# A change to a kernel

A Trainium2 kernel in Tile. Each change is traced through the code before it is run; then its result is given, and at the end why.

## The inputs

From the reference program:

~~~python
D_MODEL = 1024
BATCH = 1
SEQ = 1024
DEPTH = 1
MIX_WIDTH = D_MODEL
HEAD_DIM = 64
N_HEADS = (MIX_WIDTH // 2) // HEAD_DIM
N_KV_HEADS = 2
ATTN_WIDTH = N_HEADS * HEAD_DIM
KV_WIDTH = N_KV_HEADS * HEAD_DIM
CONV_CH = MIX_WIDTH - ATTN_WIDTH
CONV_GROUPS = CONV_CH // HEAD_DIM
CONV_W = 31
IN_WIDTH = ATTN_WIDTH + 2 * KV_WIDTH + 2 * CONV_CH
Q_BLOCK = 128
GRID_W = 64
ROPE_THETA = 10000.0
ROPE_AXIS_DIM = HEAD_DIM // 2
N_KEYS = 128
N_EXPERTS = N_KEYS * N_KEYS
PEER_HEADS = 8
PEER_DQ = 256
PEER_TOPK = 16
TOKEN_CHUNK = 128
EPS = 1e-6
kernel_name = "hybrid_conv_gqa_peer_encoder"
_drawn_inputs = setup_inputs
def setup_inputs(seed: int = 0) -> dict:
    key = jax.random.key(seed)
    ks = jax.random.split(key, 16)
    f32 = jnp.float32
    nrm = lambda k, shp, sc: jax.random.normal(k, shp, f32) * sc
    return {
        "x": nrm(ks[0], (BATCH, SEQ, D_MODEL), 1.0),
        "norm1_g": 1.0 + nrm(ks[1], (D_MODEL,), 0.02),
        "w_in": nrm(ks[2], (D_MODEL, IN_WIDTH), D_MODEL ** -0.5),
        "q_norm_g": 1.0 + nrm(ks[3], (HEAD_DIM,), 0.02),
        "k_norm_g": 1.0 + nrm(ks[4], (HEAD_DIM,), 0.02),
        "conv_dw": nrm(ks[5], (CONV_W, 1, CONV_CH), CONV_W ** -0.5),
        "conv_b": nrm(ks[6], (CONV_CH,), 0.01),
        "conv_ln_g": 1.0 + nrm(ks[7], (CONV_CH,), 0.02),
        "conv_ln_b": nrm(ks[8], (CONV_CH,), 0.01),
        "w_out": nrm(ks[9], (MIX_WIDTH, D_MODEL), MIX_WIDTH ** -0.5),
        "norm2_g": 1.0 + nrm(ks[10], (D_MODEL,), 0.02),
        "peer_wq": nrm(ks[11], (D_MODEL, PEER_HEADS * PEER_DQ), D_MODEL ** -0.5),
        "peer_keys": nrm(ks[12], (2, N_KEYS, PEER_DQ // 2), (PEER_DQ // 2) ** -0.5),
        "peer_u": nrm(ks[13], (N_EXPERTS, D_MODEL), D_MODEL ** -0.5),
        "peer_v": nrm(ks[14], (N_EXPERTS, D_MODEL), 0.3),
        "final_g": 1.0 + nrm(ks[15], (D_MODEL,), 0.02),
    }
def setup_inputs(seed=0):
    import zlib
    import numpy as np
    out = dict(_drawn_inputs(seed))
    spreads = {}
    factors = {'norm1_g': 3.265,
     'q_norm_g': 8.0,
     'k_norm_g': 8.0,
     'conv_b': 14.269,
     'conv_ln_g': 11.79,
     'conv_ln_b': 23.676,
     'norm2_g': 9.994,
     'final_g': 8.215}
    for name, (base, spread) in spreads.items():
        noise = np.random.default_rng([zlib.crc32(name.encode()), seed]).standard_normal(out[name].shape)
        drawn = base * np.exp(spread * noise) if base else spread * noise
        out[name] = __import__('jax').numpy.asarray(drawn.astype(out[name].dtype))
    for name, factor in factors.items():
        out[name] = (out[name] * factor).astype(out[name].dtype)
    return out
~~~

## The kernel

This version passes the check below. Parts that the changes do not touch are left out, as marked.

~~~python
from contextlib import ExitStack
import numpy as np
import concourse.bass as bass
import concourse.tile as tile
from concourse import mybir
import concourse._compat as _compat
def _warn_once_fixed(msg, *args, **kwargs):
    kwargs.pop("level", None)
_compat.warn_once_per_call_stack = _warn_once_fixed
_compat.log.warn_once_per_call_stack = _warn_once_fixed
try:
    import concourse.bass as _b
# ... lines 13 to 22 left out
AX = mybir.AxisListType
# ... lines 24 to 26 left out
P = 128
D = 1024
T = 1024
NT = T // P
DC = D // P
NH = 8
HD = 64
# ... lines 34 to 65 left out
def peer_block(tc, I, out, dbg=None):
    nc = tc.nc
    ctx = ExitStack()
    V, A, G, PE, SY = nc.vector, nc.scalar, nc.gpsimd, nc.tensor, nc.sync
    def f(ap):
        return ap.bitcast(F32)
    def bc(ap, n, axis):
        s = list(ap.shape)
        return ap.unsqueeze(axis).to_broadcast(s[:axis] + [n] + s[axis:])
# ... lines 75 to 77 left out
    def chain(*gens):
        for g_ in gens:
            yield from g_
    const = ctx.enter_context(tc.tile_pool(name="const", bufs=1))
    small = ctx.enter_context(tc.tile_pool(name="small", bufs=4))
# ... lines 83 to 89 left out
    def rpow(dst, src, n, scale):
        m = small.tile([P, 16], F32, name="rp")
        G.tensor_scalar(m[:, :n], src, scale, EPS, op0=ALU.mult, op1=ALU.add)
        G.tensor_tensor(dst, m[:, :n], mhalf[:, :n], op=ALU.pow)
    def rms_scale(src, junk):
        ss = small.tile([P, 1], F32, name="ss")
        A.activation(junk, src, AF.Square, accum_out=ss[:])
        rs = small.tile([P, 1], F32, name="rs")
        rpow(rs[:], ss[:], 1, 1.0 / D)
        return rs
    def split(hi, lo, src, hi_eng=A, lo_eng=V):
        if hi_eng is A:
# ... lines 102 to 109 left out
    with ExitStack() as fr:
# ... lines 111 to 122 left out
        def taps_v(c, n=T):
            V.tensor_scalar(y[c][:, :n], hp[c][:, 0:n], cw[:, c, 0:1], cvec[:, 0, c:c + 1], op0=ALU.mult, op1=ALU.add)
            yield
            for w in range(1, CW):
                V.scalar_tensor_tensor(y[c][:, :n], hp[c][:, w:w + n], cw[:, c, w:w + 1], y[c][:, :n],
                                       op0=ALU.mult, op1=ALU.add)
                if n == T or w % 2 == 0:
                    yield
        def taps_p(c, h0=0):
            A.activation(y[c][:, h0:], hp[c][:, h0:T], AF.Identity, bias=cvec[:, 0, c:c + 1], scale=cw[:, c, 0:1])
            yield
            for w in range(1, CW):
                for o in range(h0, T, 512):
                    m = cm_.tile([P, 512], F32, name="cm", tag="cm", bufs=2)
                    A.activation(m[:], hp[c][:, w + o:w + o + 512], AF.Copy, scale=cw[:, c, w:w + 1])
                    G.tensor_tensor(y[c][:, o:o + 512], y[c][:, o:o + 512], m[:], op=ALU.add)
                    yield
        class Steps:
            def __init__(self):
                self.q = []
            def add(self, gen):
                self.q.append(gen)
            def adv(self, n):
                while n > 0 and self.q:
                    if next(self.q[0], "end") == "end":
                        self.q.pop(0)
                    else:
                        n -= 1
        ct_v, ct_p = Steps(), Steps()
        with ExitStack() as st:
            a_ = st.enter_context(tc.tile_pool(name="A", bufs=1))
            ps = st.enter_context(tc.tile_pool(name="psA", bufs=2, space=PSUM))
# ... lines 155 to 177 left out
            ol = dict(i=0)
# ... lines 179 to 187 left out
            def prep_b(t):
                h = raws.pop(("x", t))
# ... lines 190 to 198 left out
            def wsplit_ag(b, lo_eng=V):
                raw = raws.pop(("ag", b))
# ... lines 201 to 204 left out
            def wsplit_q(kind, j, lo_eng):
                raw = raws.pop((kind, j))
# ... lines 207 to 221 left out
            def ag_mul(c, th):
                pa, sg = PA.pop((c, th))
# ... lines 224 to 251 left out
            def norm1(t, src, nh, tag):
                sq = a_.tile([P, nh * HD], F32, name="sq", tag=tag, bufs=RH if tag == "h" else 3)
                A.activation(sq[:], src, AF.Square)
                ss = small.tile([P, 10], F32, name="ss10")
                V.tensor_reduce(ss[:, :nh], sq[:].rearrange("p (h d) -> p h d", d=HD), axis=AX.X, op=ALU.add)
                rs10 = small.tile([P, 10], F32, name="rs10")
                rpow(rs10[:, :nh], ss[:, :nh], nh, 1.0 / HD)
                NQ[t, nh] = rs10
            def norm2(t, src, nh, tag, dst):
                rs10 = NQ.pop((t, nh))
# ... lines 262 to 271 left out
                G.tensor_tensor(dst, n[:], t2[:], op=ALU.add)
# ... lines 273 to 276 left out
            def k2(t):
                kr = a_.tile([P, 2, HD], F32, name="kr", tag="kr", bufs=3)
                norm2(t, PK.pop(t)[:, 0:128], 2, "nk", kr[:])
                KR[t] = kr
            def k3(t):
                kr = KR.pop(t)
# ... lines 283 to 292 left out
            def q2(t):
                norm2(t, PQ.pop(t)[:], 8, "h", Q[:, t, :].rearrange("p (h d) -> p h d", d=HD))
                RP.pop(t)
# ... lines 296 to 321 left out
            ag_sg(3, 0)
            prep_a(6)
            prep_b(5)
            prep_a(7)
            prep_b(6)
            prep_b(7)
            ag_mul(3, 0)
            V.tensor_scalar(gq[:, 0:2, :], gq[:, 0:2, :], HD ** -0.5, None, op0=ALU.mult)
            ag_mm(3, 1, 1)
            wsplit_ag(4, G)
            ag_mm(3, 1, 0)
            ag_sg(3, 1)
            wsplit_ag(0, G)
            ag_mul(3, 1)
            WAG.pop(3), WAG.pop(7)
            ct_v.add(taps_v(3))
            for c in (0, 1):
                for th in range(2):
                    for k in (1, 0):
                        ag_mm(c, th, k)
                        if c == 0 and th == 1:
                            wsplit_ag(1 + 4 * k)
                        if c == 1 and th == 0:
                            wsplit_q("kv", 1 - k, (V, G)[k])
                        if c == 1 and th == 1:
                            wsplit_q("q", 1 - k, (V, G)[k])
                        ct_v.adv(1)
                        if k == 0:
                            ag_sg(c, th)
                            ag_mul(c, th)
                        ct_v.adv(CV1 - 1)
                        ct_p.adv(CP1 - th)
                WAG.pop(c), WAG.pop(c + 4)
                (ct_p if c == 0 else ct_v).add((taps_p if c == 0 else taps_v)(c))
            def kew(t):
                rope_w(t, 2)
                k1(t)
                k2(t)
                RP.pop(t)
            def qew(t):
                rope_w(t, 0)
                q1(t)
                ct_v.adv(CV2)
                q2(t)
                ct_p.adv(CP2)
            rope_ld(0)
            for t in range(NT):
                kv_mm(t)
                if t > 0:
                    kew(t - 1)
                if t < NT - 1:
                    rope_ld(t + 1)
                if t > 2:
                    k3(t - 3)
                if t == 1:
                    wsplit_q("q", 2, V)
                if t == 4:
                    wsplit_q("q", 3, V)
            for t in range(NT):
                q_mm(t)
                if t == 0:
                    kew(NT - 1)
                    k3(NT - 3)
                if t == 1:
                    k3(NT - 2)
                    k3(NT - 1)
                rope_ld(t)
                if t == 2:
                    wsplit_ag(6, V)
                if t == 4:
                    wsplit_ag(2, V)
                if t > 0:
                    qew(t - 1)
            for th in range(2):
                for k in (1, 0):
                    ag_mm(2, th, k)
                    if th == 0 and k == 1:
                        qew(NT - 1)
                    if k == 0:
                        ag_sg(2, th)
# ... lines 402 to 409 stand in the diff
        xp = ctx.enter_context(tc.tile_pool(name="xp", bufs=1, side=RIGHT))
        X = xp.tile([P, NT, D], F32, name="X")
        with ExitStack() as st:
            b_ = st.enter_context(tc.tile_pool(name="B", bufs=1))
            ps = st.enter_context(tc.tile_pool(name="psB", bufs=1, space=PSUM))
            st.enter_context(tc.manual_schedule())
            alt = dict(on=False)
            def side_bank(name):
                return ps.tile([P, 512], F32, name=name, tag="x", bufs=1)
            def layernorm_steps():
                avg = b_.tile([P, P], F32, name="avg")
                V.memset(avg[:], 1.0 / 512)
                vv = small.tile([P, NT], F32, name="vv")
                for th in range(2):
                    s_ = slice(th * 512, th * 512 + 512)
                    yield "p"
                    pm = side_bank("pm")
                    for c in range(NCT):
                        PE.matmul(pm[:], avg[:], y[c][:, s_], start=c == 0, stop=c == NCT - 1)
                    sqs = []
                    for c in range(NCT):
                        yield "c" if c % 2 == 0 else "q"
                        V.tensor_tensor(y[c][:, s_], y[c][:, s_], pm[:], op=ALU.subtract)
# ... lines 433 to 438 stand in the diff
                        for c in range(NCT):
                            PE.matmul(pv[:, 2 * t4:2 * t4 + 2], sqs[c][:, t4 * P:(t4 + 1) * P], ones[:, 0:2],
# ... lines 441 to 446 stand in the diff
                    s_ = slice(th * 512, th * 512 + 512)
                    yield "c"
                    dgs = []
                    for t4 in range(4):
                        dg = b_.tile([P, P], F32, name="dg", tag="dg", bufs=4)
                        V.tensor_scalar(dg[:], ident[:], rv[:, th * 4 + t4:th * 4 + t4 + 1], None, op0=ALU.mult)
                        dgs.append(dg)
                    yield "p"
                    pr = side_bank("pr")
                    for t4 in range(4):
                        PE.matmul(pr[:, t4 * P:(t4 + 1) * P], ones[:], dgs[t4][:], start=True, stop=True)
# ... lines 458 to 463 stand in the diff
                    for c in range(NCT):
                        A.activation(y[c][:, s_], y[c][:, s_], AF.Silu, bias=cvec[:, 2, c:c + 1], scale=cvec[:, 1, c:c + 1])
            WO = {}
            def wo_load(c):
                raw = b_.tile([P, D], F32, name="woraw", tag="woraw", bufs=1)
                SY.dma_start(raw[:], I["w_out"][c])
                WO[c] = raw
            def wo_split(c, hl, lo_eng=G):
                split(hl[0], hl[1], WO[c][:], lo_eng=lo_eng)
                WO[c] = hl
            def outproj(t, src):
                mT = [b_.tile([P, 4, P], F32R, name=f"mT{p}", tag=f"mT{p}", bufs=2) for p in range(2)]
                if src is None:
                    c0 = 4
                    for c in range(NCT):
                        if c % 2 == 0:
                            yield "q"
                        split(mT[0][:, c, :], mT[1][:, c, :], y[c][:, t * P:(t + 1) * P])
                else:
                    c0 = 0
                    yield "p"
                    pt = ps.tile([P, 4, P], F32, name="pmT", tag="x", bufs=1)
                    for j in range(4):
                        PE.transpose(pt[:, j, :], src[:, j * P:(j + 1) * P], ident[:])
                    yield "c"
                    split(mT[0][:], mT[1][:], pt[:])
                def mms(po, n0, cs):
                    for c in cs:
                        mm3(po, mT[0][:, c, :], mT[1][:, c, :], WO[c0 + c][0][:, n0:n0 + 512], WO[c0 + c][1][:, n0:n0 + 512],
                            c == 0, c == 3)
                if alt["on"]:
                    yield "p"
                    po = ps.tile([P, D], F32, name="pwo", tag="S", bufs=2)
                    mms(po[:, 0:512], 0, range(4))
                    mms(po[:, 512:], 512, range(4))
                    yield "c"
                    V.tensor_tensor(X[:, t, :], X[:, t, :], po[:], op=ALU.add)
                    return
                for n0 in (0, 512):
                    yield "p"
                    po = ps.tile([P, 512], F32, name="pwo", tag="x", bufs=1)
                    mms(po[:], n0, (0, 1))
                    yield "p"
                    mms(po[:], n0, (2, 3))
                    yield "c"
# ... lines 509 to 514 stand in the diff
                    if c < 6:
                        wo_split(c, [cv.tile([P, D], F32R, name=f"wo{c}{p}", tag="hp", bufs=4)[:] for p in range(2)])
                    else:
                        wo_split(c, [PT[p][:, c - 6].rearrange("p a b -> p (a b)") for p in range(2)], lo_eng=V)
            units = [(t, h) for t in range(NT) for h in range(NH)]
            NU = len(units)
# ... lines 521 to 537 stand in the diff
                A.copy(qd[:], bc(Q[:, t, h * HD:(h + 4) * HD].rearrange("p (h d) -> p h d", d=HD), 2, 2))
                QD[g] = qd
            def qt_make(g):
                qd = QD.pop(g)
                pt = ps.tile([P, 4, P], F32, name="ptq", tag="pt", bufs=2)
                for j in range(4):
                    PE.transpose(pt[:, j, :], qd[:, j].rearrange("p a b -> p (a b)"), ident[:])
                qh = b_.tile([P, 4, P], F32R, name="qh", tag="qh", bufs=2)
                ql = b_.tile([P, 4, P], F32R, name="ql", tag="ql", bufs=2)
                split(qh[:], ql[:], pt[:])
                qT[g] = (qh, ql)
            def s_mm(u):
                t, h = units[u]
                kv = h // (NH // 2)
                qh, ql = qT[u // 4]
                S = ps.tile([P, T], F32, name="S", tag="S", bufs=2)
                for n0 in (0, 512):
# ... lines 555 to 567 stand in the diff
            PT = [b_.tile([P, 4, NT, P], F32R, name=f"PT{p}") for p in range(2)]
            def p_tr(u):
                Pm = Pm_.pop(u)
                for q4 in range(2):
                    pt = ps.tile([P, 4, P], F32, name="ptP", tag="pt", bufs=2)
                    for j in range(4):
                        PE.transpose(pt[:, j, :], Pm[:, (q4 * 4 + j) * P:(q4 * 4 + j + 1) * P], ident[:])
                    split(PT[0][:, u % 4, q4 * 4:q4 * 4 + 4, :], PT[1][:, u % 4, q4 * 4:q4 * 4 + 4, :], pt[:])
            OT = {}
            def pv(u):
                t, h = units[u]
                kv = h // (NH // 2)
                op = ps.tile([P, 2 * P + P], F32, name="ot", tag="op", bufs=1)
                ot = op[:, :2 * P].rearrange("p (a q) -> p a q", a=2)
                for kt in range(NT):
                    for p in range(2):
                        PE.matmul(ot, VV[:, kt, kv].rearrange("p a d -> p (a d)"), PT[p][:, u % 4:u % 4 + 2, kt, :],
                                  start=kt == 0 and p == 0, stop=kt == NT - 1 and p == 1)
                os_ = b_.tile([P, 2, P], F32, name="os", tag="os", bufs=2)
                A.copy(os_[:], ot)
                OT[u] = (op, os_)
            def pfold(u):
                t, h = units[u]
                op, os_ = OT.pop(u)
                if h == 0:
                    mo_[t] = b_.tile([P, NH, HD], F32, name="mo", tag="mo", bufs=2)
                fo = op[:, 2 * P:].rearrange("p (h d) -> p h d", d=HD)
                for j in range(2):
                    PE.matmul(fo[:, j, :], os_[:, j, :], fold[:], start=True, stop=True)
                rz = small.tile([P, 2], F32, name="rz")
                V.reciprocal(rz[:], sums_[t][:, h:h + 2])
                V.tensor_tensor(mo_[t][:, h:h + 2, :], fo, bc(rz[:], HD, 2), op=ALU.mult)
                if h == NH - 2:
                    mo = mo_.pop(t)
                    if dbg is not None and "att" in dbg:
                        SY.dma_start(dbg["att"][t], mo[:].rearrange("p a b -> p (a b)"))
                    pend.append(outproj(t, mo[:].rearrange("p a b -> p (a b)")))
            wo_load(0)
            for t in range(NT):
                SY.dma_start(X[:, t, :], I["x"][t * P:(t + 1) * P, :])
            qd_copy(0)
# ... lines 609 to 620 stand in the diff
                if u + 2 < NU:
                    s_mm(u + 2)
                if u % 4 == 1 and 4 * g < NU and (u + 3) // 4 == g:
                    qt_make(g)
                if u % 2 == 0 and 0 < u <= NU:
                    pv(u - 2)
                slot("p")
                if u % 2 == 1 and 1 < u <= NU + 1:
# ... lines 629 to 635 stand in the diff
                        wo_load(u + 1)
                ct_v.adv(1)
                if not ct_v.q and not ct_p.q and not side["started"]:
                    side["started"] = True
                    convq += [layernorm_steps(), wo_conv((4, 5))]
                slot("q")
            alt["on"] = True
            ct_v.adv(1000)
            ct_p.adv(1000)
# ... lines 645 to 651 stand in the diff
                for c in range(NCT):
                    SY.dma_start(dbg["y"][c], y[c][:])
    if dbg is not None and "x2" in dbg:
        SY.dma_start(dbg["x2"].rearrange("(t p) d -> p t d", p=P), X[:])
    if dbg is not None and dbg.get("stop") == "front":
        for t in range(NT):
            SY.dma_start(out[t * P:(t + 1) * P, :], X[:, t, :])
        ctx.close()
        return
    ND = NT - NG
    TD = ND * P
    SD = dram.tile([NT, P, 2 * PH, NK], F32, name="SD")
    GD = dram.tile([max(TD // TB, 1), P, NK, TB], F32, name="GD")
    HDm = dram.tile([K0, P, TD], F32, name="HDm")
    HND = dram.tile([max(NG, 1), P, D], F32, name="HND")
    gp = ctx.enter_context(tc.tile_pool(name="gp", bufs=1))
    h_ = ExitStack()
    hp_ = h_.enter_context(tc.tile_pool(name="hnp", bufs=1))
    HN = [hp_.tile([P, DC, TD], F32R, name=f"HN{p}") for p in range(2)]
    u_ = ExitStack()
    tk = u_.enter_context(tc.tile_pool(name="tk", bufs=1))
    up = u_.enter_context(tc.tile_pool(name="up", bufs=1))
    psu = u_.enter_context(tc.tile_pool(name="psU", bufs=1, space=PSUM))
    ge, gg = {}, {}
    iota = tk.tile([P, NK], F32, name="iota")
    SY.dma_start(iota[:], I["iota"])
    keys = up.tile([P, 2, NK], F32, name="keys")
    SY.dma_start(keys[:], I["keysT"])
    HG = [up.tile([P, DC, NG * P], F32R, name=f"HG{p}") for p in range(2)] if NG else None
    def hnorm(t, wp, g2):
        h = wp.tile([P, D], F32, name="hn", tag="hn", bufs=2)
        rs = rms_scale(X[:, t, :], h[:])
        V.scalar_tensor_tensor(h[:], X[:, t, :], rs[:], g2[:], op0=ALU.mult, op1=ALU.mult)
        if t < NG:
            A.dma_start(HND[t], h[:])
        if dbg is not None and "hn" in dbg:
            SY.dma_start(dbg["hn"][t * P:(t + 1) * P, :], h[:])
        dst, o = (HG, t * P) if t < NG else (HN, (t - NG) * P)
        for q4 in range(2):
            pt = psu.tile([P, 4, P], F32, name="ptH", tag="g", bufs=2)
            for j in range(4):
                PE.transpose(pt[:, j, :], h[:, (q4 * 4 + j) * P:(q4 * 4 + j + 1) * P], ident[:])
            split(dst[0][:, q4 * 4:q4 * 4 + 4, o:o + P], dst[1][:, q4 * 4:q4 * 4 + 4, o:o + P], pt[:])
    with tc.tile_pool(name="wp", bufs=1) as wp:
        g2 = wp.tile([P, D], F32, name="g2")
        SY.dma_start(g2[:], row("norm2_g"))
        for t in (*range(NG, NT), *range(NG)):
            hnorm(t, wp, g2)
    gb = u_.enter_context(tc.tile_pool(name="gb", bufs=1))
    cuts = [(a, b) for a, b in (((0, 3), (3, ND - 3)) if ND in (5, 6) else [(a, min(4, ND - a)) for a in range(0, ND, 4)])]
    groups = [(HN, a, NG + a, b) for a, b in cuts] + ([(HG, 0, 0, NG)] if NG else [])
    blocks = [(g, blk) for g in groups for blk in range(2 * PH)]
    wst = {}
    def wload(b):
        if b < len(blocks):
            raw = up.tile([P, DC, P], F32, name="wqr", tag="raw", bufs=2)
            SY.dma_start(raw[:], I["peer_wq"][blocks[b][1]])
            wst["raw", b] = raw
    def wsplit(b):
        if b < len(blocks):
            hi = up.tile([P, DC, P], F32R, name="wqh", tag="uh", bufs=2)
            lo = up.tile([P, DC, P], F32R, name="wql", tag="ul", bufs=2)
            split(hi[:], lo[:], wst.pop(("raw", b))[:], lo_eng=G)
            wst["w", b] = (hi, lo)
    def wmat(b):
        (src, o, t0, n), blk = blocks[b]
        N = n * P
        hi, lo = wst.pop(("w", b))
        pq = psu.tile([P, 2, 512], F32, name="pqT", tag="h", bufs=2)
        for dc in range(DC):
            mm3(pq[:, 0, :N], hi[:, dc, :], lo[:, dc, :], src[0][:, dc, o * P:o * P + N],
                src[1][:, dc, o * P:o * P + N], dc == 0, dc == DC - 1)
        wst["pq", b] = pq
    def wevac(b):
        if 0 <= b < len(blocks):
            N = blocks[b][0][3] * P
            qt = up.tile([P, 512], F32, name="qt", tag="qt", bufs=2)
            A.copy(qt[:, :N], wst.pop(("pq", b))[:, 0, :N])
            wst["qt", b] = qt
    def wscore(b):
        if 0 <= b < len(blocks):
            (src, o, t0, n), blk = blocks[b]
            qt = wst.pop(("qt", b))
# ... lines 735 to 738 left out
    def wstore(b):
        if 0 <= b < len(blocks):
            (src, o, t0, n), blk = blocks[b]
            so = up.tile([P, 4, NK], F32, name="so", tag="so", bufs=1)
            A.copy(so[:, :n, :], wst.pop(("sp", b))[:, :n, :])
# ... lines 744 to 756 left out
    def topk1(t, hd):
# ... lines 758 to 761 left out
        s_ = SS.pop((t, hd))
        for half in range(2):
            top16(s_[:, half, :], NK, v[:, half, hd, :], ix[:, half, hd, :])
    def topk2(t):
        v, ix = VI.pop(t)
# ... lines 767 to 771 left out
        for (dst, src) in ((cs, v), (ci, xf)):
            o = 0
            a = 0
            while a < KK:
                b = a
                while b < KK and NB[b] == NB[a]:
                    b += 1
                na, nb = b - a, NB[a]
                G.tensor_tensor(dst[:, :, o:o + na * nb].rearrange("p h (a b) -> p h a b", a=na),
                                bc(src[:, 0, :, a:b], nb, 3), bc(src[:, 1, :, 0:nb], na, 2), op=ALU.add)
                o += na * nb
                a = b
        yield 0.4
        tv = tk.tile([P, PH, KK], F32, name="tv", tag="tv", bufs=1)
        pi = tk.tile([P, PH, KK], U32, name="pi", tag="pi", bufs=1)
        for hd in range(PH):
            top16(cs[:, hd, :], NCAND, tv[:, hd, :], pi[:, hd, :])
            if hd % 2:
                yield 1.2
# ... lines 791 to 804 left out
        yield 0.4
        for hd in range(PH):
            eq = eqs.pop(hd)
            V.scalar_tensor_tensor(eq[:], eq[:], 0.0, bc(ci[:, hd, :], KK, 1), op0=ALU.is_equal, op1=ALU.mult)
            V.tensor_reduce(e[:, hd, :], eq[:], axis=AX.X, op=ALU.add)
            diff(hd + 2)
            yield 1.8
        z = small.tile([P, PH], F32, name="z")
        V.tensor_reduce(z[:], d[:], axis=AX.X, op=ALU.add)
        rz = small.tile([P, PH], F32, name="rz2")
        V.reciprocal(rz[:], z[:])
        pool = gp if t < NG else tk
        g = pool.tile([P, PH * KK], F32, name=f"g{t}" if t < NG else "g", **({} if t < NG else dict(tag="g", bufs=1)))
        V.tensor_tensor(g[:].rearrange("p (h k) -> p h k", h=PH), d[:], bc(rz[:], KK, 2), op=ALU.mult)
        ei = pool.tile([P, PH * KK], I32, name=f"ei{t}" if t < NG else "ei", **({} if t < NG else dict(tag="ei", bufs=1)))
        V.tensor_copy(ei[:], e[:].rearrange("p h k -> p (h k)"))
        if dbg is not None and "e" in dbg:
# ... lines 822 to 838 left out
        yield 1.4
# ... lines 840 to 851 left out
    def gmat(g):
        o1, o2 = onehot.pop(g)
# ... lines 854 to 857 left out
    def gevac(g):
        pg = gps.pop(g)
# ... lines 860 to 864 left out
        if q == TB // 4 - 1:
            for k in range(2):
                A.dma_start(GD[b, :, k * 64:k * 64 + 64, :], gblk[b][k][:])
            gblk.pop(b)
    class Gather:
# ... lines 870 to 874 left out
        def issue(self):
            ph, t, k = self.seq[self.ni]
            r = rp.tile([P, D], F32, name="rows", tag="rows", bufs=NROW)
            G.indirect_dma_start(out=r[:], out_offset=None, in_=I["peer_v" if ph else "peer_u"],
                                 in_offset=bass.IndirectOffsetOnAxis(ap=ge[t][:, k:k + 1], axis=0))
            self.rows[self.ni] = r
            self.ni += 1
        def adv(self, n=1):
            for _ in range(n):
                if self.nc >= len(self.seq):
                    return
                while self.ni < len(self.seq) and self.ni < self.nc + NROW:
                    self.issue()
                ph, t, k = self.seq[self.nc]
                r = self.rows.pop(self.nc)
# ... lines 890 to 903 left out
                else:
                    V.scalar_tensor_tensor(X[:, t, :], r[:], self.aa[t][:, k:k + 1], X[:, t, :], op0=ALU.mult, op1=ALU.add)
# ... lines 906 to 915 left out
    def usplit(i, pool):
        raw = RAW.pop(("u", i))
# ... lines 918 to 921 left out
    def useg(i, hps, d0, d1):
# ... lines 923 to 928 left out
        if d1 == DC:
            UW.pop(i)
# ... lines 931 to 935 left out
    tilesA = list(range(NG, NG + ND_A))
    tilesB = list(range(NG + ND_A, NT))
# ... lines 938 to 943 left out
    ks = dict(i=0, gen=None, sl=0, b=0, credit=0.0)
    ones_ = [k for k in klist if k[0] == "1"]
    def kprefetch():
        n1 = sum(1 for k in klist[:ks["i"]] if k[0] == "1")
        while ks["sl"] < len(ones_) and ks["sl"] < n1 + 2 and (ks["b"] >= ones_[ks["sl"]][3] or ks["b"] >= len(blocks) + 4):
            sload(*ones_[ks["sl"]][1:3])
            ks["sl"] += 1
    def kstep():
        if ks["gen"] is not None:
            c = next(ks["gen"], None)
            if c is not None:
                return c
            ks["gen"] = None
# ... lines 957 to 970 left out
        ks["gen"] = topk2(k[1])
        return kstep()
    def kadv(us):
        ks["credit"] = min(ks["credit"] + us, 6.0)
        while ks["credit"] > 0:
            c = kstep()
            if c is None:
                return
            ks["credit"] -= c
    gs_ = dict(g=0)
# ... lines 981 to 999 left out
    with tc.manual_schedule():
# ... lines 1001 to 1019 left out
        ust = dict(i=0, seg=0, hps=None, prev=None)
# ... lines 1021 to 1023 left out
        def ustep():
# ... lines 1025 to 1031 left out
            if sg == 1 and ust["prev"] is not None:
# ... lines 1033 to 1044 left out
        while gs_["g"] < NGRP or gps or ust["i"] < K0:
# ... lines 1046 to 1054 left out
        while True:
            ks["credit"] = 1.0
            if kstep() is None:
                break
    u_.close()
    rp = ctx.enter_context(tc.tile_pool(name="rp", bufs=1, side=RIGHT))
    with ExitStack() as vs:
        vp = vs.enter_context(tc.tile_pool(name="vp", bufs=1))
        psv = vs.enter_context(tc.tile_pool(name="psV", bufs=1, space=PSUM))
        def final(t):
            o = rp.tile([P, D], F32, name="o", tag="rows", bufs=NROW)
            rs = rms_scale(X[:, t, :], o[:])
            V.scalar_tensor_tensor(o[:], X[:, t, :], rs[:], gf[:], op0=ALU.mult, op1=ALU.mult)
# ... lines 1068 to 1086 left out
        def vsplit(i):
            raw = RAW.pop(("v", i))
# ... lines 1089 to 1097 left out
        def amake(i, mid=lambda: None):
            ho = HO.pop(i)
# ... lines 1100 to 1118 left out
        def rotate(w, i):
            t, n = rot[w]
            todo = list(range(last[w] + 1, i + 1))
# ... lines 1122 to 1129 left out
            V.tensor_tensor(X[:, NG + t, n:n + 512], X[:, NG + t, n:n + 512], pr[:], op=ALU.add)
# ... lines 1131 to 1137 left out
        for i in range(NK):
# ... lines 1139 to 1145 left out
            if nx in HP:
                HO[nx] = gelu_(HP.pop(nx), vp)
# ... lines 1148 to 1171 left out
            CH.pop(i - WIN, None)
# ... lines 1173 to 1177 left out
        for j, (t, n) in enumerate(pers):
            V.tensor_tensor(X[:, NG + t, n:n + 512], X[:, NG + t, n:n + 512], acc[j][:], op=ALU.add)
# ... lines 1180 to 1185 left out
def host_arrays(inputs):
# ... lines 1187 to 1198 left out
    r["conv_vec"] = c(np.stack([i[n].reshape(NCT, P).T for n in ("conv_b", "conv_ln_g", "conv_ln_b")], axis=1))
# ... lines 1200 to 1214 left out
    S = np.concatenate([-sn, sn], -1).reshape(T, HD)
    r["rope"] = c(np.stack([C, S], axis=1).reshape(NT, P, 2, HD))
# ... lines 1217 to 1228 left out
~~~

## The check

Each version is built for the chip and then run in the instruction-level simulator with its race detector on. The run must end, and the outputs must be finite and agree with the reference within bounds. A version can fail by a data race, a semaphore race, a deadlock, NaN or inf, wrong values, a read of memory that it has not written, or a refusal by the build. The simulator fills memory that was never written with NaN and refuses most reads of bytes that still belong to an earlier tile. Tile gives a tile its slot at its first write; tiles of one tag take their slots in the order in which the code first writes them, while other ready work may be reordered; a deadlock over slots is found when the kernel is built. The race detector takes semaphore waits and drains, with what follows from them, as order. Queue order serves between TensorE's matmuls and transposes, except in the row-tile case below; on another engine it does not order a compute instruction's write after an earlier compute instruction's read, whatever the distance. It also counts as data races, when nothing orders them, two engines on one PSUM bank and 32-partition quadrant, reads included; two matmuls from different row tiles of one tiling mode into one bank and quadrant; and two Pool instructions in which different Q7 cores both read or both write the same 16 partitions, the cores being counted from each operand's start partition. A wait on an engine's compute instruction covers its earlier compute instructions. Most reads of SBUF or PSUM bytes last written under another tensor's name are refused, padding included.

## Change 1, to the kernel above

~~~diff
--- before.py
+++ after.py
@@ -402,8 +402,7 @@
                         ag_mul(2, th)
                     ct_v.adv(CV3)
                     ct_p.adv(CP3)
-            ct_v.add(taps_v(2, 512))
-            ct_p.add(taps_p(2, 512))
+            ct_v.add(taps_v(2))
         if dbg is not None and "hp" in dbg:
             for c in range(NCT):
                 SY.dma_start(dbg["hp"][c], hp[c][:])
@@ -433,6 +432,7 @@
                         q_ = cv.tile([P, 512], F32, name="csq", tag="hp", bufs=4)
                         A.activation(q_[:], y[c][:, s_], AF.Square)
                         sqs.append(q_)
+                    yield "x"
                     yield "p"
                     pv = side_bank("pv")
                     for t4 in range(4):
@@ -441,6 +441,7 @@
                                       start=c == 0, stop=c == NCT - 1)
                     yield "c"
                     V.tensor_copy(vv[:, th * 4:th * 4 + 4], pv[:, 0:8].rearrange("p (a b) -> p a b", b=2)[:, :, 0])
+                    yield "x"
                 rv = small.tile([P, NT], F32, name="rv")
                 rpow(rv[:], vv[:], NT, 1.0 / 512)
                 for th in range(2):
@@ -458,6 +459,7 @@
                     for c in range(NCT):
                         yield "c" if c % 2 == 0 else "q"
                         V.tensor_tensor(y[c][:, s_], y[c][:, s_], pr[:], op=ALU.mult)
+                    yield "x"
                 for th in range(2):
                     s_ = slice(th * 512, th * 512 + 512)
                     yield "c"
@@ -509,6 +511,7 @@
                     V.tensor_tensor(X[:, t, n0:n0 + 512], X[:, t, n0:n0 + 512], po[:], op=ALU.add)
             def wo_conv(cs):
                 for c in cs:
+                    yield "x"
                     yield "q"
                     wo_load(c)
                     yield "q"
@@ -521,17 +524,24 @@
             QD, qT, Pm_, mo_, sums_, S_ = {}, {}, {}, {}, {}, {}
             pend = []
             convq = []
-            side = dict(gen=None, need=None, started=False)
+            side = dict(it=None, started=False)
             def slot(s):
-                if side["gen"] is None:
+                it = side["it"]
+                if it is None:
                     if not pend and not convq:
                         return
-                    side["gen"] = (pend or convq).pop(0)
-                    side["need"] = next(side["gen"])
-                if side["need"] == s:
-                    side["need"] = next(side["gen"], None)
-                    if side["need"] is None:
-                        side["gen"] = None
+                    it = (pend or convq).pop(0)
+                    if not isinstance(it, list):
+                        it = [it, next(it)]
+                if it[1] == "x":
+                    if pend:
+                        convq.insert(0, it)
+                        it = [pend[0], next(pend.pop(0))]
+                    else:
+                        it[1] = next(it[0], None)
+                if it[1] == s:
+                    it[1] = next(it[0], None)
+                side["it"] = it if it[1] is not None else None
             def qd_copy(g):
                 t, h = units[4 * g]
                 qd = b_.tile([P, 4, 2, HD], F32, name="qd", tag="qd", bufs=1)
@@ -555,13 +565,17 @@
                     PE.matmul(S[:, n0:n0 + 512], qh[:, h % 4, :], KP[:, kv, n0:n0 + 512], start=True, stop=False)
                     PE.matmul(S[:, n0:n0 + 512], ql[:, h % 4, :], KP[:, kv, n0:n0 + 512], start=False, stop=True)
                 S_[u] = S
+            MX = {}
+            def s_max(u):
+                mx = small.tile([P, 1], F32, name="mx")
+                V.tensor_reduce(mx[:], S_[u][:], axis=AX.X, op=ALU.max, negate=True)
+                MX[u] = mx
             def s_exp(u):
                 t, h = units[u]
                 S = S_.pop(u)
                 if h == 0:
                     sums_[t] = small.tile([P, NH], F32, name="sums")
-                mx = small.tile([P, 1], F32, name="mx")
-                V.tensor_reduce(mx[:], S[:], axis=AX.X, op=ALU.max, negate=True)
+                mx = MX.pop(u)
                 Pm = b_.tile([P, T], F32, name="Pm", tag="Pm", bufs=2)
                 A.activation(Pm[:], S[:], AF.Exp, bias=mx[:], accum_out=sums_[t][:, h:h + 1])
                 Pm_[u] = Pm
@@ -609,12 +623,15 @@
             qt_make(0)
             s_mm(0)
             s_mm(1)
+            s_max(0)
             s_exp(0)
-            s_exp(1)
+            s_max(1)
             for u in range(NU + 4):
                 slot("c")
                 if u < NU:
                     p_tr(u)
+                if u + 1 < NU:
+                    s_exp(u + 1)
                 g = (u + 4) // 4
                 if u % 4 == 0 and 4 * g < NU:
                     qd_copy(g)
@@ -629,7 +646,7 @@
                     pfold(u - 3)
                 ct_p.adv(AP1)
                 if u + 2 < NU:
-                    s_exp(u + 2)
+                    s_max(u + 2)
                 if u < 4:
                     wo_split(u, [b_.tile([P, D], F32R, name=f"wo{u}{p}", tag="wo", bufs=8)[:] for p in range(2)])
                     if u + 1 < 4:
@@ -645,7 +662,7 @@
             if not side["started"]:
                 convq += [layernorm_steps(), wo_conv((4, 5))]
             convq += [wo_conv((6, 7))] + [outproj(t, None) for t in range(NT)]
-            while side["gen"] is not None or pend or convq:
+            while side["it"] is not None or pend or convq:
                 for s in "cpq":
                     slot(s)
             if dbg is not None and "y" in dbg:
~~~

### Trace

1. The diff, hunk by hunk.
   - Front: `taps_v(2, 512)` and `taps_p(2, 512)` become `taps_v(2)`. Touches y[2], hp[2], and the cm tag by one user fewer.
   - `layernorm_steps`: `yield "x"` before the pv bank, after the vv copy, and after the pr multiplies. PSUM tag "x", tag "hp" (csq), vv, rv.
   - `wo_conv`: `yield "x"` at the head of each c. Tags woraw and hp.
   - `slot`: state becomes `side["it"]`, a list [generator, need], with preemption at "x".
   - `s_exp` is split; `s_max` holds mx in `MX`. Tags mx, S, Pm, sums.
   - Prologue and loop: s_max(u+2) stands where s_exp(u+2) was; s_exp(u+1) comes after p_tr(u).
   - The drain loop tests `side["it"]`.

2. Coverage of y[2]. Before, the V half wrote columns 0 to 511 and `taps_p(2, 512)` wrote 512 to 1023. With n=T, the first instruction writes `y[c][:, :n]` = 0:1024 from `hp[c][:, 0:n]`, and taps w=1..CW-1 read `hp[c][:, w:w + n]`, ending at 1024+30 = 1054 for w=30. Does hp reach 1054? Its allocation is left out, but the old taps_p at o=512 read `w + o : w + o + 512`, also 30+512+512 = 1054, on the same hp[2]. The same bytes are read, so the range is covered. Engine legality: V with per-partition scalars from cw and cvec, all fp32, the shape that taps_v(3) has. The arithmetic is the same sum of 31 products. No column is missed.

3. Does anything read y before the taps finish? Layernorm starts in the loop only under `not ct_v.q and not ct_p.q`. Steps.adv pops a generator only when it returns "end", so an empty queue means every tap has been issued. taps_v(2) now takes 31 yields rather than 16, so it may end later. If it outlasts the 68 trips, `ct_v.adv(1000)` runs first and `if not side["started"]` then adds layernorm. Both paths are ordered in the code, and Tile derives the waits from y's accesses.

4. Slots of S (bufs=2). Prologue: s_mm(0), s_mm(1), s_max(0), s_exp(0), s_max(1).
   - u=0: p_tr(0) pops Pm 0; s_exp(1) pops S 1 and MX 1; s_mm(2) needs the slot of S 0, whose last reader s_exp(0) is earlier in the code; s_max(2).
   - u=1: p_tr(1), s_exp(2), s_mm(3) takes S 1's slot, last read by s_exp(1); s_max(3).
   - u=30: p_tr(30), s_exp(31), s_mm(32) takes S 30's slot, read by s_exp(30) in trip 29; s_max(32).
   - u=62: s_exp(63); 64 is not below NU, so no s_mm or s_max. u=63: p_tr(63), no s_exp(64).
   Every release precedes its next first write, so no slot cycle forms under manual_schedule. No KeyError: MX[u] is set one trip earlier each time.

5. Pm (bufs=2): s_exp(u+1) writes the slot of Pm u-1, whose reader p_tr(u-1) came in trip u-1. Closed. mx (small, bufs=4): at most two are live. sums: the tile for t is first written by s_exp(8t), in trip 8t-1, and last read by pfold(8t+6) in trip 8t+9. At trip 8t+7 tile t+1 begins; two live out of four. pfold(u-3) reads columns h and h+1 of units u-3 and u-2, whose exps ran in trips u-4 and u-3. Written before read.

6. Could the split of max and exp produce a PSUM collision? V reads S(u+2) at the end of trip u; A reads S(u+1) at the head of the same trip. S takes two banks per slot, so they are different banks. On one S, `A.activation(... bias=mx[:])` reads what V wrote after its whole read, so the exp waits for the reduce. The PE write of S(u+2) into S(u)'s slot waits for A's s_exp(u), which in turn waited for V. The Trainium skill counts any two engines on one bank and quadrant as a collision; this chain orders all three.

7. The new `slot`. A fresh generator gives [gen, next(gen)]. For layernorm the need is "p"; for wo_conv it is "x"; for outproj(t, src) "p". At "x" with pend empty, next advances: wo_conv gives "q", layernorm gives "p" or "c", or at the end of its first loop runs the rv code and gives "c". No two "x" follow each other, so a single advance suffices. At the end of a generator it[1] is None and side["it"] clears.
   With pend filled: `convq.insert(0, it)` and `[pend[0], next(pend.pop(0))]`. Python evaluates pend[0] first, then pops that same object, so the list pairs a generator with its own need. When it finishes, `(pend or convq).pop(0)` returns the list, the isinstance test leaves it whole, and it is still at "x". Nothing is lost or run twice.

8. What is live at each "x", given that tag "x" has one bank? Before pv: all four subtracts reading pm have been issued, so pmT or pwo can take the bank. After the vv copy: pv's reader is issued. After the pr multiplies: pr's four readers are issued. In wo_conv: no bank, and woraw was consumed by wo_split of the previous c. csq tiles stay live (hp, 4 of 4), but outproj takes no slot of tag hp. dg tiles were already read by the pr matmuls. No interrupting tile needs a slot whose holder's reader lies later in the code.

9. Is convq order kept? The interrupted item returns to index 0, so layernorm, wo_conv(4,5), wo_conv(6,7), outproj(t, None) stay in sequence; WO[4..7] and normalised y precede the readers. outproj(t, None) never yields "x". wo_conv((6,7)) writes PT only after the loop, where pv(62) came in trip 64. If an attention outproj interrupts it in the drain, that one reads WO[0..3], and with alt on uses tag "S", free after s_exp(63).

10. mo (bufs=2): mo(t+2) is first written at pfold of unit 8(t+2), trip 8t+19; mo(t) is queued at trip 8t+9. Its transposes need the next "p" slot once the side item reaches an "x" or ends. The longest stretch without "x" is p,c,q,c,q, about three trips, or one outproj of about six. So transposes are issued well before trip 8t+19. The preemption shortens this wait; no cycle.

11. Accumulations X[:, t, :] commute apart from rounding and each is one V instruction with tracked dependencies. SBUF: no new tiles, mx keeps its tag, cm loses users. The drain loop steps "c","p","q" and handles "x" inside any of them, so it ends.

12. Weighing: no fault was reached. The riskiest new access is the "x" bank and csq tiles held across a preemption, the bank closed by the yields standing after the last reader of pm, pv and pr, the csq tiles by outproj taking no slot of tag hp. Next is s_exp(u+1) reading MX one trip late, closed by `mx = MX.pop(u)` and the S slot order of step 4. The forecast is that the version runs to the end with the right values.

Verdict before the run: it passes the check (chance of passing: 93 in 100).

### Result

The version passed the check.

## Why change 1 passed

A near version deadlocked:

~~~text
DeadlockException: Deadlock detected!
Tile woraw_4765 (needed by I-4766, InstDMACopy from kernel.py::468) is waiting for a slot of tag 'woraw' (without tag= or offset=, a tile's tag is its name) of pool 'B' (bufs=1); all of that tag's slots are held by woraw_4759.
Tile mo_4484 (needed by I-4489, InstTensorTensor from kernel.py::602) is waiting for a slot of tag 'mo' (without tag= or offset=, a tile's tag is its name) of pool 'B' (bufs=2); all of that tag's slots are held by mo_3748, mo_4116.
Tile ot_4514 (needed by I-4515, InstMatmult from kernel.py::587) is waiting for a slot of tag 'op' of pool 'psB' (bufs=1); all of that tag's slots are held by ot_4428.
[cut]
~~~

From that version to this one (the hunks that bear on the fault; 2 others are left out):

~~~diff
--- before.py
+++ after.py
@@ -433,4 +433,5 @@
                         A.activation(q_[:], y[c][:, s_], AF.Square)
                         sqs.append(q_)
+                    yield "x"
                     yield "p"
                     pv = side_bank("pv")
@@ -441,4 +442,5 @@
                     yield "c"
                     V.tensor_copy(vv[:, th * 4:th * 4 + 4], pv[:, 0:8].rearrange("p (a b) -> p a b", b=2)[:, :, 0])
+                    yield "x"
                 rv = small.tile([P, NT], F32, name="rv")
                 rpow(rv[:], vv[:], NT, 1.0 / 512)
@@ -458,4 +460,5 @@
                         yield "c" if c % 2 == 0 else "q"
                         V.tensor_tensor(y[c][:, s_], y[c][:, s_], pr[:], op=ALU.mult)
+                    yield "x"
                 for th in range(2):
                     s_ = slice(th * 512, th * 512 + 512)
@@ -521,15 +525,22 @@
             pend = []
             convq = []
-            side = dict(gen=None, need=None, started=False)
+            side = dict(it=None, started=False)
             def slot(s):
-                if side["gen"] is None:
+                it = side["it"]
+                if it is None:
                     if not pend and not convq:
                         return
-                    side["gen"] = (pend or convq).pop(0)
-                    side["need"] = next(side["gen"])
-                if side["need"] == s:
-                    side["need"] = next(side["gen"], None)
-                    if side["need"] is None:
-                        side["gen"] = None
+                    it = (pend or convq).pop(0)
+                    if not isinstance(it, list):
+                        it = [it, next(it)]
+                if it[1] == "x":
+                    if pend:
+                        convq.insert(0, it)
+                        it = [pend[0], next(pend.pop(0))]
+                    else:
+                        it[1] = next(it[0], None)
+                if it[1] == s:
+                    it[1] = next(it[0], None)
+                side["it"] = it if it[1] is not None else None
             def qd_copy(g):
                 t, h = units[4 * g]
~~~

The easiest break was tag `mo` (bufs=2). `pfold(8t+6)` queues the outproj of `mo(t)` in trip 8t+9, and `pfold(8(t+2))` first writes `mo(t+2)` in trip 8t+19. The outproj's `PE.transpose` calls, which read `mo(t)`, must be written in the code before that.

Without the `yield "x"` points, `slot` keeps one generator until it ends. Layernorm's needs are p,c,q,c,q,p,c twice, then c,p,c,q,c,q twice, then c,c: about 17 trips at one need per `slot` call. An outproj queued near its start can miss the ten-trip gap. The near version's message fits: `mo_4484` waits while `mo_3748` and `mo_4116` hold both slots. The `ot` wait fits as a link of the cycle: tag `op` has one slot, `ot_4428` is freed by the multiply in `pfold` that first writes `mo_4484`, and the next `pv` matmul, waiting on TensorE, stands in the code before the outproj transposes that would free `mo_3748`. The `woraw` wait is likely downstream; the cut message does not give the whole cycle.

Here `convq.insert(0, it)` parks layernorm at an "x", and `it = [pend[0], next(pend.pop(0))]` starts the outproj. The longest stretch between "x" points is c,p,c,q,c,q, three trips, so the transposes come in time. At each "x" in layernorm the readers of `pm`, `pv` or `pr` are already written, so the single bank of tag "x" can pass to the outproj.

The deciding rule comes from the code and the message: under `manual_schedule`, a slot is never freed if a reader of its tile stands, on its engine, behind work that waits for the first write that needs that slot.

On a chip. No chip run of this version is shown, and a pass in the simulator leaves that open.

The trace in hindsight. Step 10 decided it, with the right trip numbers 8t+9 and 8t+19. One count in it is false: "The longest stretch without "x" is p,c,q,c,q". The stretch in the `pr` loop is c,p,c,q,c,q, six needs; it still spans three trips. Steps 7 and 8 rightly close the preemption and the "x" bank. The pass settles the doubts about the S slots and the late `MX` read in the simulator. Layernorm's start trip rests on left-out constants, which the trace did not need.

To carry over. When side work shares one scheduler with a consumer that frees a double-buffered tile, count the trips of its longest uninterruptible stretch against the trip where the tile two later in that tag, which needs its slot, is first written, and check that no single-bank tile whose bank the interrupting work needs is still unread at each preemption point.
